# A change to a kernel

A Trainium2 kernel in Tile. Each change is traced through the code before it is run; then its result is given, and at the end why.

## The inputs

From the reference program:

~~~python
D_MODEL = 1024
BATCH = 1
SEQ = 2048
DEPTH = 1
DEC_BATCH = 8
DEC_SEQ = 16
PAST_LEN = 2048
CHUNK = 64
N_META = 16
A_HEADS = 8
A_HEAD_DIM = 64
A_WIDTH = A_HEADS * A_HEAD_DIM
A_DECAY_LORA = 64
A_AAA_LORA = 64
A_GATE_LORA = 128
A_COLS = 3 * A_WIDTH + A_DECAY_LORA + A_AAA_LORA + A_GATE_LORA
B_HEADS = 4
B_HEAD_DIM = 128
B_WIDTH = B_HEADS * B_HEAD_DIM
B_CONV = 4
B_COLS = 4 * B_WIDTH + 2 * B_HEADS
D_MIX = A_WIDTH + B_WIDTH
D_IN = A_COLS + B_COLS
D_FF = 2816
FFN_CONV = 3
RMS_EPS = 1e-6
GN_EPS = 64e-5
kernel_name = "hymba_rwkv7_mlstm_convffn_stream_step"
_first_inputs = setup_inputs
_narrow_inputs = setup_inputs
~~~

The reference program's inputs, by name, type and shape:

~~~text
x_prompt: float32 [1, 2048, 1024]
x_sample: float32 [8, 16, 1024]
state_rwkv_shift: float32 [1, 8, 1792]
state_rwkv_wkv: float32 [1, 8, 8, 64, 64]
state_mlstm_conv: float32 [1, 8, 3, 1024]
state_mlstm_C: float32 [1, 8, 4, 128, 128]
state_mlstm_n: float32 [1, 8, 4, 128]
state_mlstm_m: float32 [1, 8, 4]
state_ffn_conv: float32 [1, 8, 2, 2816]
meta_tokens: float32 [16, 1024]
norm_mix: float32 [1, 1024]
w_in: float32 [1, 1024, 3848]
a_mu: float32 [1, 1792]
a_w0: float32 [1, 512]
a_w2: float32 [1, 64, 512]
a_a0: float32 [1, 512]
a_a2: float32 [1, 64, 512]
a_g2: float32 [1, 128, 512]
a_k_k: float32 [1, 512]
a_k_a: float32 [1, 512]
a_r_k: float32 [1, 512]
a_ln_w: float32 [1, 512]
a_ln_b: float32 [1, 512]
b_conv_w: float32 [1, 4, 1024]
b_conv_b: float32 [1, 1024]
b_i_bias: float32 [1, 4]
b_f_bias: float32 [1, 4]
b_hn_w: float32 [1, 512]
w_out: float32 [1, 1024, 1024]
norm_ffn: float32 [1, 1024]
w_up: float32 [1, 1024, 5632]
ffn_conv_w: float32 [1, 3, 2816]
ffn_conv_b: float32 [1, 2816]
w_down: float32 [1, 2816, 1024]
norm_final: float32 [1024]
~~~

## The kernel

This version passes the check below. Parts that the changes do not touch are left out, as marked.

~~~python
import functools
import itertools
import math
from contextlib import ExitStack, contextmanager
import numpy as np
import concourse.bass as bass
import concourse.tile as tile
from concourse import mybir
from concourse._compat import with_exitstack
F32 = mybir.dt.float32
F32R = mybir.dt.float32r
AF = mybir.ActivationFunctionType
ALU = mybir.AluOpType
PSUM = bass.MemoryType.PSUM
DRAM = bass.MemoryType.DRAM
D = 1024
KD = D // 128
NS, LS = 8, 16
NSAMP = NS * LS
NMETA = 16
SEQ = 2048
NT = NSAMP + NMETA + SEQ
PAD = 48
N0 = 272
NW = 384
SEGS = [(0, N0)] + [(N0 + i * NW, NW) for i in range(5)]
GROUPS = [[0, 1], [2, 3], [4, 5]]
FF = 2816
NFF = FF // 128
CHUNKS = [(0, 5), (5, 10), (10, 14), (14, 18), (18, 22)]
EPS = 1e-6
GN_EPS = 64e-5
NEG = -1.0e30
DK = 128 ** -0.5
CDEC = -0.5 * math.exp(-0.5)
def staggered(segs, lag):
    return [(t - i * lag, g) for t in range(KD + lag * (len(segs) - 1)) for i, g in enumerate(segs) if 0 <= t - i * lag < KD]
PAR = {}
_o = 0
for _n, _w in (("mu", 14), ("w0", 4), ("a0", 4), ("k_k", 4), ("k_a", 4), ("r_k", 4), ("ln_w", 4), ("ln_b", 4),
               ("cw", 32), ("cb", 8), ("hn", 4), ("nm", 8), ("nf", 8), ("nl", 8), ("fw", 66), ("fb", 22)):
    PAR[_n] = (_o, _w)
    _o += _w
NPAR = _o
CT_R, CT_K, CT_V, CT_WA, CT_G, CT_Q2, CT_K2, CT_V2, CT_O2, CT_GATE = 0, 4, 8, 12, 13, 14, 18, 22, 26, 30
def consts():
    c = {}
    p = np.arange(128)
    s, t = p % 64, np.arange(64)
    c["ident"] = np.eye(128)
    c["id64"] = (s[:, None] == t[None]).astype(float)
    st, inc = (s[:, None] < t[None]), (s[:, None] <= t[None])
    blk = (s[:, None] // 16 == t[None] // 16)
    c["msk"] = np.concatenate([st, inc, st & blk, inc & blk], 1)
    lev = []
    for l in (4, 5):
        m = 1 << l
        lev.append((s[:, None] // (2 * m) == t[None] // (2 * m)) & ((s[:, None] // m) % 2 == 0) & ((t[None] // m) % 2 == 1))
    c["lev"] = np.concatenate(lev, 1)
    j = np.arange(128)
    ok = p[:, None] <= j[None]
    oks = ok & (p[:, None] // 16 == j[None] // 16)
    c["mm"] = np.concatenate([np.where(ok, 0.0, NEG), np.where(oks, 0.0, NEG)], 1)
    c["seq8"] = (p[:, None] // 16 == np.arange(8)[None])
    c["seq4"] = (s[:, None] // 16 == np.arange(4)[None])
    c["blk"] = (p[:, None] // 64 == j[None] // 64)
    c["one"] = np.ones((128, 1))
    off, o = {}, 0
    arrs = []
    for k, v in c.items():
        v = np.ascontiguousarray(v, dtype=np.float32)
        off[k] = (o, v.shape[1])
        o += v.shape[1]
        arrs.append(v)
    return np.concatenate(arrs, 1), off
CONST, COFF = consts()
KN = {'at_mt': 'front',
# ... lines 78 to 192 left out
def trunk_kernel(ctx: ExitStack, tc: tile.TileContext, A):
    nc = tc.nc
    V, S, G, T = nc.vector, nc.scalar, nc.gpsimd, nc.tensor
    first = [True]
    def knob(name, default):
        v = KN.get(name, default)
        return KN.get(name + "0", v) if first[0] else v
    @contextmanager
    def rank(stage):
        o = knob(stage, 0)
        tc.cur_priority += o
        yield
        tc.cur_priority -= o
    def ranked(stage):
        def wrap(f):
            @functools.wraps(f)
            def g(*a, **k):
                with rank(stage):
                    return f(*a, **k)
            return g
        return wrap
    turn = {}
    def move(name, out, src, scale=None, eng="S"):
        e = knob(name, eng)
        turn[name] = turn.get(name, 0) + 1
        e = e[turn[name] % len(e)]
        if e == "S":
            if scale is None:
                S.copy(out, src)
            else:
                S.activation(out, src, AF.Copy, scale=scale)
        elif scale is None:
            (V if e == "V" else G).tensor_copy(out, src)
        else:
            (V if e == "V" else G).tensor_scalar(out, src, scale, None, op0=ALU.mult)
    def tt(name, out, a, b, op, eng="G"):
        e = knob(name, eng)
        turn[name] = turn.get(name, 0) + 1
        (V if e[turn[name] % len(e)] == "V" else G).tensor_tensor(out, a, b, op=op)
    cp = ctx.enter_context(tc.tile_pool(name="cp", bufs=1))
    dr = ctx.enter_context(tc.tile_pool(name="dr", bufs=1, space=DRAM))
    wp = ctx.enter_context(tc.tile_pool(name="wp", bufs=1))
    big = ctx.enter_context(tc.tile_pool(name="big", bufs=2))
    cst = cp.tile([128, CONST.shape[1]], F32, name="cst")
    par = cp.tile([128, NPAR], F32, name="par")
    late = []
    def C(n, rows=128):
        o, w = COFF[n]
        return cst[:rows, o:o + w]
    def PR(n, i, w=1):
        o = PAR[n][0]
        return par[:, o + i:o + i + w]
    rsd = cp.tile([128, len(SEGS), 3], F32, name="rsd")
    mhalf = cp.tile([128, 8], F32, name="mhalf")
    V.memset(mhalf, -0.5)
    ident, id64, blk, one = C("ident"), C("id64"), C("blk"), C("one")
    def derived(n, w, op):
        t = cp.tile([128, w], F32, name="d_" + n)
        late.append(lambda: op(t))
        return t
    def half(n):
        w = PAR[n][1]
        return derived(n, w, lambda t: V.tensor_scalar(t, PR(n, 0, w), 0.5, None, op0=ALU.mult))
    w0h, a0h, ka2, kk2, hnh = half("w0"), half("a0"), half("k_a"), half("k_k"), half("hn")
    cwh, cbh, fwh, fbh = half("cw"), half("cb"), half("fw"), half("fb")
    ka1 = derived("ka1", 4, lambda t: V.tensor_scalar(t, ka2, -1.0, 1.0, op0=ALU.mult, op1=ALU.add))
    mu1 = derived("mu1", 14, lambda t: V.tensor_scalar(t, PR("mu", 0, 14), -1.0, 1.0, op0=ALU.mult, op1=ALU.add))
    yd, xd = ([dr.tile([128, KD, n], F32, name=f"{x}d{s}") for s, (_, n) in enumerate(SEGS)] for x in "yx")
    def f32(ap):
        return ap.bitcast(F32)
    def mmd(out, lhsT, rhs, start=True, stop=True):
        for h in (0, 64):
            T.matmul(out[h:h + 64], lhsT[h:h + 64], rhs[h:h + 64], start=start, stop=stop)
    HALF = [slice(0, 64), slice(64, 128)]
    def gemm(ps, pairs, order=0):
        hh, hl, lh = (lambda w: (w[0], w[2])), (lambda w: (w[0], w[3])), (lambda w: (w[1], w[2]))
        if order == 0:
            seq = [f(w) for w in pairs for f in (hh, hl, lh)]
        elif order == 1:
            seq = [f(w) for f in (hh, lh, hl) for w in pairs]
        elif order == 2:
            seq = [f(w) for f in (hh, hl, lh) for w in pairs]
        else:
            seq = [f(w) for w in pairs for f in (hh, lh)] + [hl(w) for w in pairs]
        for i, (w, x) in enumerate(seq):
            T.matmul(ps, w, x, start=i == 0, stop=i == len(seq) - 1)
    def tok_tiles(n):
        return [(o, min(128, n - o)) for o in range(0, n, 128)]
    def rs_pow(ss, rs):
        G.tensor_scalar(rs, ss, 1.0 / D, EPS, op0=ALU.mult, op1=ALU.add)
        G.tensor_tensor(rs, rs, mhalf[:, :3], op=ALU.pow)
    def bcast(ps, rs, n):
        for i, (o, r) in enumerate(tok_tiles(n)):
            T.matmul(ps[:, o:o + r], rs[:r, i:i + 1].to_broadcast([r, 128]), ident[:r, :r], start=True, stop=True)
    def rs_bcast(ps, ss, rs, n):
        rs_pow(ss, rs)
        bcast(ps, rs, n)
    def token_sums(pr, acc, n):
        ss = cp.tile([128, 3], F32, name="tss", tag="tss", bufs=2)
        if n % 128:
            G.memset(ss, 1.0)
        for i, (o, r) in enumerate(tok_tiles(n)):
            T.matmul(pr[:r, i:i + 1], acc[:, o:o + r], one, start=True, stop=True)
        for i, (o, r) in enumerate(tok_tiles(n)):
            V.tensor_copy(ss[:r, i:i + 1], pr[:r, i:i + 1])
        return ss
    def split_acts(name, half, n, src=None, scale=None, raws=None):
        hl = [big.tile([128, KD * NW], F32R, name=name + x, tag=f"big{half % 2}") for x in ("hi", "lo")]
        hi, lo = (t[:, :KD * n].rearrange("p (k t) -> p k t", t=n) for t in hl)
        for k0 in range(0, KD, 2):
            raw = raws[k0 // 2] if raws else wp.tile([128, 2, NW], F32, name="xraw", tag="xraw", bufs=2)
            if src is not None:
                nc.sync.dma_start(raw[:, :, :n], src[:, k0:k0 + 2])
            if scale is not None:
                for j in range(2):
                    scale(raw[:, j, :n], k0 + j)
            S.copy(hi[:, k0:k0 + 2, :n], raw[:, :, :n])
            V.tensor_tensor(lo[:, k0:k0 + 2, :n], raw[:, :, :n], f32(hi[:, k0:k0 + 2, :n]), op=ALU.subtract)
        return hi, lo
    @ranked("lw")
    def load_w(src, cache=None):
        nk = src.shape[1]
        w = wp.tile([128, 2, KD, 128], F32R, name="w", tag="w", bufs=KN.get("b_w", 4))
        hi, lo = w[:, 0], w[:, 1]
        if cache in WC:
            nc.gpsimd.dma_start(w, WC[cache][:])
            return hi, lo
        raw = wp.tile([128, KD, 128], F32, name="wraw", tag="wraw", bufs=2)
        nc.sync.dma_start(raw[:, :nk], src)
        S.copy(hi[:, :nk], raw[:, :nk])
        tt("e_lo", lo[:, :nk], raw[:, :nk], f32(hi[:, :nk]), ALU.subtract, eng="V")
        seen.append(cache)
        if cache is not None and len(seen) > KN.get("wc1", 0):
            WC[cache] = dr.tile([128, 2, KD, 128], F32R, name=f"wc{cache}")
            nc.scalar.dma_start(f32(WC[cache][:]), f32(w))
        return hi, lo
    WC, seen = {}, []
    psp = ctx.enter_context(tc.tile_pool(name="ps", bufs=1, space=PSUM))
    banks = KN.get("ps", {"gm": 2, "a": 1, "m": 1, "iv": 2, "ch": 2})
    def pt(tag, shape=(128, 512)):
        tag = knob("t_" + tag, tag.split("_")[0])
        t = psp.tile([128, 512], F32, name="ps_" + tag, tag=tag, bufs=banks[tag])[:, :math.prod(shape[1:])]
        if len(shape) == 2:
            return t
        return t.rearrange("p (a b) -> p a b", b=shape[2]) if len(shape) == 3 else t.rearrange("p (a b c) -> p a b c", b=shape[2], c=shape[3])
    with ExitStack() as p1:
        pool = lambda n, b, **k: p1.enter_context(tc.tile_pool(name=n, bufs=b, **k))
        kp = pool("kp", 1)
        ep = pool("ep", 1)
        sp = pool("sp", 2)
        stp = pool("stp", 2)
        raws = [ep.tile([128, 2, NW], F32, name="kb", tag="kb", bufs=KN.get("b_kb", 1))]
        ar = ep.tile([128, 2, 2, NW], F32, name="ar", tag="ar", bufs=2)
        raws += [ar[:, 0], ar[:, 1]]
        raws.append(wp.tile([128, 2, NW], F32, name="xraw", tag="xraw", bufs=2))
        for i, raw in enumerate(raws):
            (nc.sync, nc.scalar)[i % 2].dma_start(raw[:, :, :N0], A["xT"][:, 2 * i:2 * i + 2, :N0])
        nc.scalar.dma_start(par, A["par"])
        nc.sync.dma_start(cst, A["cst"])
        for op in late:
            op()
        lw2 = kp.tile([128, 2, 512], F32, name="lw2")
        nc.sync.dma_start(lw2, A["lora"])
        shs = kp.tile([128, 14, 8], F32, name="shs")
        nc.sync.dma_start(shs, A["st_shift"])
        cvs = kp.tile([128, 8, 8, 3], F32, name="cvs")
        nc.sync.dma_start(cvs, A["st_conv"])
        ns0 = kp.tile([128, 4, 8], F32, name="ns0")
        nc.sync.dma_start(ns0, A["st_n"])
        gb = kp.tile([4, 10], F32, name="gb")
        nc.sync.dma_start(gb, A["gb"])
        so_sh = kp.tile([128, 14, 9], F32, name="so_sh")
        so_cv = kp.tile([128, 8, 9, 3], F32, name="so_cv")
        so_m = kp.tile([4, 9], F32, name="so_m")
        h_sh = kp.tile([128, 14], F32, name="h_sh")
        h_cv = kp.tile([128, 8, 3], F32, name="h_cv")
        mp = kp.tile([4, 1], F32, name="mp")
        V.memset(mp, 0.0)
        s0 = [big.tile([128, KD * NW], F32, name=f"s0{i}", tag="big1") for i in range(2)]
        cns2 = [t[:, 0:1056].rearrange("p (q e) -> p q e", e=132) for t in s0]
        zs2 = [t[:, 1056:1568].rearrange("p (q d) -> p q d", d=64) for t in s0]
        uv0 = s0[0][:, 1568:2080].rearrange("p (a q d) -> p a q d", a=2, d=64)
        sz2 = [t[:, 2080:2336].rearrange("p (i t) -> p i t", i=2) for t in s0]
        cq = s0[0][:, 2336:2464]
        qn = s0[0][:, 2464:2592]
        ve = s0[1][:, 2336:2336 + 516].rearrange("p (q e) -> p q e", e=129)
        zrow = kp.tile([4, 1], F32, name="zrow")
        V.memset(zrow, 0.0)
        stk = kp.tile([128, NW], F32, name="stk")
        V.memset(stk, 0.0)
        ngs = kp.tile([128, NW], F32, name="ngs")
        Z = []
        CN = []
        for u in range(4):
            z = stp.tile([128, 64], F32, name=f"z{u}")
            V.memset(z, 0.0)
            Z.append(z)
            cn = stp.tile([128, 132], F32, name=f"cn{u}")
            V.memset(cn, 0.0)
            CN.append(cn)
        def build_h0():
            n = SEGS[0][1]
            acc = et("gg")
            for k in range(KD):
                q = et(("rm", "km", "vm")[k % 3]) if k else acc
                S.activation(q[:, :n], raws[k // 2][:, k % 2, :n], AF.Square)
                if k:
                    V.tensor_tensor(acc[:, :n], acc[:, :n], q[:, :n], op=ALU.add)
            ss = sp.tile([128, 3], F32, name="ss")
            rs = sp.tile([128, 3], F32, name="rs")
            G.memset(ss, 1.0)
            pr, tt = pt("m"), tok_tiles(n)
            for i, (o, r) in enumerate(tt):
                T.matmul(pr[:r, i:i + 1], acc[:, o:o + r], one, start=True, stop=True)
            for i, (o, r) in enumerate(tt):
                V.tensor_copy(ss[:r, i:i + 1], pr[:r, i:i + 1])
            rb = pt("m")
            rs_bcast(rb, ss, rs, n)
            return split_acts("h", 0, n, None, lambda r, k: V.scalar_tensor_tensor(
                r, r, PR("nm", k), rb[:, :n], op0=ALU.mult, op1=ALU.mult), raws)
        @ranked("bh")
        def build_h(s):
            c0, n = SEGS[s]
            tt = tok_tiles(n)
            ss = sp.tile([128, 3], F32, name="ss")
            rs = sp.tile([128, 3], F32, name="rs")
            if n % 128:
                G.memset(ss, 1.0)
            for i, (o, r) in enumerate(tt):
                xt = wp.tile([128, D], F32, name="xt", tag="wraw", bufs=2)
# ... lines 423 to 428 left out
        def proj(w, h, s):
            n = SEGS[s][1]
            p = pt("gm")
            gemm(p[:, :n], [(w[0][:, k], w[1][:, k], h[0][:, k, :n], h[1][:, k, :n]) for k in range(KD)], KN.get("g1", 0))
            return p
        def et(tag, w=NW, bufs=2):
            return ep.tile([128, w], F32, name=tag, tag=tag, bufs=bufs)
        def mcols(s):
            return 320 if s == 0 else NW
        @ranked("rproj")
        def shifted(w, h, s, ct, out):
            n = SEGS[s][1]
            p = proj(w, h, s)
            pb = et("pb", 388, 2)
            last = s == len(SEGS) - 1
            parts = []
            if s == 0:
                sm = pb[:, :136].rearrange("p (s t) -> p s t", t=17)
                V.memset(pb[:, 136:136 + 49], 0.0)
                S.copy(sm[:, :, 1:17], p[:, :128].rearrange("p (s t) -> p s t", t=16))
                S.copy(pb[:, 185:329], p[:, 128:N0])
                G.tensor_copy(sm[:, :, 0:1], shs[:, ct, :].rearrange("p (s o) -> p s o", o=1))
                G.tensor_copy(so_sh[:, ct, 0:8].rearrange("p (s o) -> p s o", o=1), sm[:, :, 16:17])
                G.tensor_copy(h_sh[:, ct:ct + 1], pb[:, 328:329])
                o3 = out[:, :128].rearrange("p (s t) -> p s t", t=16)
                parts = [(sm[:, :, 1:17], sm[:, :, 0:16], o3), (pb[:, 137:329], pb[:, 136:328], out[:, 128:320])]
            else:
                move("e_pb", pb[:, 1:1 + n], p[:, :n])
                G.tensor_copy(pb[:, 0:1], h_sh[:, ct:ct + 1])
                dst = so_sh[:, ct, 8:9] if last else h_sh[:, ct:ct + 1]
                G.tensor_copy(dst, pb[:, n:n + 1])
                parts = [(pb[:, 1:1 + n], pb[:, 0:n], out[:, :n])]
            for cur, prev, o in parts:
                move("e_mu", o, cur, mu1[:, ct:ct + 1])
                V.scalar_tensor_tensor(o, prev, PR("mu", ct), o, op0=ALU.mult, op1=ALU.add)
        def eparts(s):
            return [(0, 8, 16, 0), (128, 3, 64, 136)] if s == 0 else [(0, 6, 64, 0)]
        @ranked("gate")
        def gates(w, h, s):
            n, m = SEGS[s][1], mcols(s)
            p = proj(w, h, s)
            li, lf, b, ga, gB = (et(t, NW, 1)[0:4] for t in ("th", "ta", "cs", "bf", "sq"))
            ng = ngs[32 * (s % 2):32 * (s % 2) + 4]
            blks = [(0, 8, 16), (128, 3, 64)] if s == 0 else [(0, 3, 128)]
            if s == 0:
                cols = [((0, 128), (0, 128)), ((128, N0), (176, 320))]
# ... lines 475 to 477 left out
            for (a0, a1), (b0, b1) in cols:
                S.activation(li[:, b0:b1], p[0:4, a0:a1], AF.Identity, bias=gb[:, 0:1])
                S.activation(lf[:, b0:b1], p[32:36, a0:a1], AF.Identity, bias=gb[:, 1:2])
                S.activation(ga[:, b0:b1], lf[:, b0:b1], AF.Abs)
                S.activation(ga[:, b0:b1], ga[:, b0:b1], AF.Exp, scale=-1.0)
                S.activation(ga[:, b0:b1], ga[:, b0:b1], AF.Ln, bias=1.0)
                V.scalar_tensor_tensor(lf[:, b0:b1], lf[:, b0:b1], 0.0, ga[:, b0:b1], op0=ALU.min, op1=ALU.subtract)
            if s == 0:
# ... lines 486 to 493 left out
            decs = sp.tile([4, 11], F32, name="decs")
            m0t = sp.tile([4, 4], F32, name="m0t")
            di = 0
            for o, nb, bl in blks:
# ... lines 498 to 503 left out
                else:
# ... lines 505 to 508 left out
                    if s == len(SEGS) - 1:
                        V.tensor_copy(so_m[:, 8:9], m0t[:, 3:4])
                m0b = m0.unsqueeze(2).to_broadcast([4, nb, bl])
                V.tensor_tensor(w3(ga), w3(ga), m0b, op=ALU.max)
                gl = end(ga)
                V.tensor_tensor(decs[:, di:di + nb], m0, gl, op=ALU.subtract)
                V.tensor_tensor(w3(gB), w3(g), gl.unsqueeze(2).to_broadcast([4, nb, bl]), op=ALU.subtract)
                S.activation(w3(stk[32:36]), w3(gB), AF.Exp)
                V.tensor_tensor(w3(gB), m0b, w3(ga), op=ALU.subtract)
                S.activation(w3(stk[64:68]), w3(gB), AF.Exp)
                di += nb
            S.activation(decs[:, :di], decs[:, :di], AF.Exp)
            V.tensor_tensor(gB[:, :m], b[:, :m], ga[:, :m], op=ALU.add)
            S.activation(stk[96:100, :m], gB[:, :m], AF.Exp, scale=-1.0)
            V.tensor_scalar(ng[:, :m], ga[:, :m], -1.0, None, op0=ALU.mult)
            tm = ep.tile([128, 4, 4, 4], F32, name="g_tm", tag="g_tm", bufs=2)
            for i, (o, L, _) in enumerate(mchunks(s)):
                q = pt("m")
                if L == 128:
                    T.transpose(q[:, :128], stk[:, o:o + L], ident)
                else:
                    T.matmul(q[:L, :128], stk[:, o:o + L], ident, start=True, stop=True)
                q4 = q[:L, :128].rearrange("p (k e) -> p k e", e=32)[:, :, 0:4]
                S.copy(tm[:L, i], q4)
                V.tensor_scalar(tm[:L, i, 1], tm[:L, i, 1], DK, None, op0=ALU.mult)
            q = pt("m")
            dec = ep.tile([128, 4, 11], F32, name="g_dec", tag="g_dec", bufs=2)
# ... lines 536 to 539 left out
        def mchunks(s):
            return [(0, 128, 1), (128, 64, 0), (192, 64, 0), (256, 64, 0)] if s == 0 else [(i * 128, 128, 0) for i in range(3)]
        def store_y(u, s, y):
            n = SEGS[s][1]
            if s == 0:
                nc.sync.dma_start(yd[s][:, u, 0:128], y[:, 0:128])
                nc.sync.dma_start(yd[s][:, u, 128:N0], y[:, 176:320])
            else:
                nc.sync.dma_start(yd[s][:, u], y[:, :n])
        @ranked("front")
        def rwkv(u, s, ws, h, lo1, lo2):
            m = mcols(s)
            rm, km, vm = et("rm"), et("km"), et("vm")
            for w, ct, o in ((ws[1], CT_K + u, km), (ws[0], CT_R + u, rm), (ws[2], CT_V + u, vm)):
                shifted(w, h, s, ct, o)
            us = slice(u * 128, (u + 1) * 128)
            pw = pt("gm")
            T.matmul(pw[:, :m], lw2[0:64, 0, us], lo1[0:64, :m], start=True, stop=True)
            th = et("th", NW, KN.get("b_th", 1))
            S.activation(th[:, :m], pw[:, :m], AF.Tanh, bias=w0h[:, u:u + 1], scale=0.5)
            pa = pt("gm")
            T.matmul(pa[:, :m], lw2[64:128, 0, us], lo1[64:128, :m], start=True, stop=True)
            ta = et("ta", NW, KN.get("b_ta", 1))
            S.activation(ta[:, :m], pa[:, :m], AF.Tanh, bias=a0h[:, u:u + 1], scale=0.5)
            pg = pt("gm")
            T.matmul(pg[:, :m], lw2[:, 1, us], lo2[:, :m], start=True, stop=True)
            gg = et("gg")
            move("e_gg", gg[:, :m], pg[:, :m])
            parts = eparts(s)
            def ev(t, p, a):
                o, nb, bl, eo = p
                return t[:, eo:eo + nb * (bl + 1)].rearrange("p (b t) -> p b t", t=bl + 1)[:, :, a:a + bl]
            def cv(t, p):
                o, nb, bl, eo = p
                return t[:, o:o + nb * bl].rearrange("p (b t) -> p b t", t=bl)
            V.tensor_scalar(th[:, :m], th[:, :m], CDEC, CDEC, op0=ALU.mult, op1=ALU.add)
            cs = et("cs", NW, KN.get("b_cs", 1))
            e1 = et("e1", 392, 1)
            for p in parts:
                o, nb, bl, eo = p
# ... lines 580 to 585 left out
            pls = sp.tile([128, 11], F32, name="pls", tag="pls", bufs=3)
# ... lines 587 to 595 left out
            kb = ep.tile([128, 2, NW], F32, name="kb", tag="kb", bufs=KN.get("b_kb", 1))
            ar = ep.tile([128, 2, 2, NW], F32, name="ar", tag="ar", bufs=2)
# ... lines 598 to 612 left out
            r2 = sp.tile([128, 6], F32, name="r2")
# ... lines 614 to 624 left out
            ad = dr.tile([6, 128, 16], F32, name=f"ad{u}_{s}")
            cm = sp.tile([128, 6, 16], F32, name="cm", tag="cm", bufs=1)
            SC, SG = {}, {}
            with rank("score"):
                for cg in cgroups:
# ... lines 630 to 637 left out
                    sc = sp.tile([128, 2, 384], F32, name="scs", tag="scs", bufs=KN.get("b_scs", 6))
                    for i, c in enumerate(cg):
                        V.scalar_tensor_tensor(sc[:, i, 0:128], psS[:, i, 0], r2[:, c:c + 1], mk, op0=ALU.mult, op1=ALU.mult)
                    dg = sp.tile([128, 2, 4, 16], F32, name="dg", tag="dg", bufs=1)
# ... lines 642 to 669 left out
            with rank("inv"):
                bt = sp.tile([48, 16, 16], F32, name="bt", tag="bt", bufs=1)
                nc.sync.dma_start(ad[:nch].rearrange("c p j -> p c j"), cm[:, :nch])
                nc.sync.dma_start(bt[:nb].rearrange("q i j -> q (i j)"), ad[:nch].rearrange("c (g i) j -> (c g) (i j)", i=16))
                tb = sp.tile([48, 2, 16, 16], F32, name="tb", tag="tb", bufs=1)
                tmp = sp.tile([48, 64], F32, name="ttmp", tag="ttmp", bufs=1)
# ... lines 676 to 684 left out
                td = dr.tile([2, nb, 256], F32, name=f"td{u}_{s}")
                nc.sync.dma_start(td[:].rearrange("a q e -> q a e"), tb[:nb].rearrange("p a i j -> p a (i j)"))
                ct = sp.tile([128, 2 * nch, 16], F32, name="ct", tag="ct", bufs=1)
                nc.sync.dma_start(ct, td[:].rearrange("a (c g) (i j) -> (g i) (a c) j", g=8, j=16))
                TAg = []
                for cg in cgroups:
                    TA = sp.tile([128, 2, 2, 64], F32, name="TA", tag="TA", bufs=KN.get("b_TA", 4))
# ... lines 692 to 698 left out
            def chain():
                st = sp.tile([128, 6, 6], F32, name="bst")
                mv = sp.tile([128, 6, 2], F32, name="bmv")
                yn = et("yn", NW, KN.get("b_yn", 2))
                def sb(t, h):
                    return t[:, :, 64:320 if h else 192].rearrange("p c (j e) -> p c j e", j=2)[:, :, :, 0:64]
                @ranked("lev")
                def levels(cg, TA):
                    k, c0 = len(cg), cg[0]
                    if s > 0 or c0 > 0:
                        cL = sp.tile([128, 2, 2, 64], F32, name="cL", tag="cL", bufs=KN.get("b_cL", 2))
# ... lines 710 to 712 left out
                        for l in range(2):
# ... lines 714 to 716 left out
                            wv = sp.tile([128, 2, 64], F32, name="wv", tag="wv")
# ... lines 718 to 730 left out
                for gi, cg in enumerate(cgroups):
                    levels(cg, TAg[gi])
                    smp = s == 0 and cg[0] == 0
                    for i, c in enumerate(cg):
# ... lines 735 to 751 left out
                        else:
# ... lines 753 to 756 left out
                            zf = sp.tile([128, 64], F32, name="zf", tag="zf")
                            move("e_zf", zf, Z[u], pl)
                            zn = stp.tile([128, 64], F32, name=f"z{u}")
# ... lines 760 to 775 left out
            def post(st, mv, yn):
                rs = sp.tile([128, 6], F32, name="brs")
# ... lines 778 to 798 left out
        def conv4(w, h, s, j, out):
            n = SEGS[s][1]
            p = proj(w, h, s)
            pb = et("pb", 388, 2)
            if s == 0:
                sm = pb[:, :152].rearrange("p (s t) -> p s t", t=19)
                V.memset(pb[:, 152:203], 0.0)
                S.copy(sm[:, :, 3:19], p[:, :128].rearrange("p (s t) -> p s t", t=16))
                S.copy(pb[:, 203:347], p[:, 128:N0])
                G.tensor_copy(sm[:, :, 0:3], cvs[:, j])
                G.tensor_copy(so_cv[:, j, 0:8], sm[:, :, 16:19])
                G.tensor_copy(h_cv[:, j], pb[:, 344:347])
                parts = [(lambda i: sm[:, :, i:i + 16], out[:, :128].rearrange("p (s t) -> p s t", t=16)),
                         (lambda i: pb[:, 152 + i:344 + i], out[:, 128:320])]
            else:
                move("e_cpb", pb[:, 3:3 + n], p[:, :n])
                G.tensor_copy(pb[:, 0:3], h_cv[:, j])
                dst = so_cv[:, j, 8] if s == len(SEGS) - 1 else h_cv[:, j]
                G.tensor_copy(dst, pb[:, n:n + 3])
                parts = [(lambda i: pb[:, i:i + n], out[:, :n])]
            m = mcols(s)
            ac = et("th", NW, KN.get("b_th", 1))
            for view, o in parts:
                av = ac[:, :128].rearrange("p (s t) -> p s t", t=16) if (s == 0 and len(view(0).shape) == 3) else (ac[:, 128:320] if s == 0 else ac[:, :n])
# ... lines 823 to 829 left out
        def mlstm(hd, s, ws, h, gt):
# ... lines 831 to 848 left out
            nd = ep.tile([128, 4, 132], F32, name="nd", tag="nd", bufs=1)
            ss = sp.tile([128, 4], F32, name="mss")
            for i, (o, L, smp) in enumerate(chs):
                cc = slice(o, o + L)
                psT = pt("m_T", (128, 2, 128))
                for j, src in enumerate((vs, ks)):
                    if L == 128:
                        T.transpose(psT[:, j], src[:, cc], ident)
                    else:
                        T.matmul(psT[:L, j], src[:, cc], ident, start=True, stop=True)
                vt = sp.tile([128, 132], F32, name="vt", tag="vt")
                G.memset(vt[:, 128:129], 1.0)
                move("e_vt", vt[:L, :128], psT[:L, 0])
                kw = sp.tile([128, 128], F32, name="kw", tag="kw")
                move("e_kw", kw[:L], psT[:L, 1], tm[:L, i, 1, hd:hd + 1])
                psS = pt("m_S", (128, 2, 128))
                T.matmul(psS[:L, 0, :L], ks[:, cc], qs[:, cc], start=True, stop=True)
                T.matmul(psS[:L, 1, :L], ident[32 * (s % 2):32 * (s % 2) + 4, 32 * (s % 2) + hd:32 * (s % 2) + hd + 1].to_broadcast([4, L]), ng[:, cc], start=True, stop=True)
                wv = sp.tile([128, 128], F32, name="mw", tag="mw")
                mk = C("mm")[:L, 128:128 + L] if smp else C("mm")[:L, 0:L]
                V.scalar_tensor_tensor(wv[:L, :L], psS[:L, 1, :L], tm[:L, i, 0, hd:hd + 1], mk, op0=ALU.add, op1=ALU.min)
                S.activation(wv[:L, :L], wv[:L, :L], AF.Exp)
                V.scalar_tensor_tensor(wv[:L, :L], psS[:L, 0, :L], DK, wv[:L, :L], op0=ALU.mult, op1=ALU.mult)
                if smp:
                    cns = cns2[hd % 2]
                    nc.sync.dma_start(cns[:, :, :128], A["st_C"][hd])
                    G.tensor_copy(cns[:, :, 128:129], ns0[:, hd].unsqueeze(2))
                    V.tensor_tensor(qn.rearrange("p (q t) -> p q t", t=16), qs[:, cc].rearrange("p (q t) -> p q t", t=16),
                                    ns0[:, hd].unsqueeze(2).to_broadcast([128, 8, 16]), op=ALU.mult)
                    psq = pt("m_q")
                    for q in range(8):
# ... lines 880 to 888 left out
                ti = sp.tile([128, 132], F32, name="ti", tag="ti")
# ... lines 890 to 903 left out
                else:
# ... lines 905 to 907 left out
                    cn = stp.tile([128, 132], F32, name=f"cn{hd}")
# ... lines 909 to 911 left out
            def tail():
                fb = sp.tile([128, 4, 3], F32, name="mfb")
# ... lines 914 to 937 left out
        def out_proj(s, ds):
            n = SEGS[s][1]
            for d in ds:
                if d % 2 == 0:
                    xo = wp.tile([128, 2, NW], F32, name="xraw", tag="xraw", bufs=2)
# ... lines 943 to 948 left out
                if d % 2:
                    nc.sync.dma_start(xd[s][:, d - 1:d + 1], xo[:, :, :n])
                    S.activation(xo[:, :, :n], xo[:, :, :n], AF.Square)
                    if d == 1:
                        acc = ys["acc"] = kp.tile([128, NW], F32, name="oacc", tag="oacc", bufs=1)
# ... lines 954 to 960 left out
        def ffn_acts(s):
            n = SEGS[s][1]
            rb = pt("gm")
            bcast(rb, rsd[:, s], n)
            return split_acts("h2", s, n, xd[s], lambda r, k: V.scalar_tensor_tensor(
                r, r, PR("nf", k), rb[:, :n], op0=ALU.mult, op1=ALU.mult))
        slots = [(s, u, u) for s in range(len(SEGS)) for u in range(4)]
        slots = slots[:-2] + [(5, 2, None), (5, 3, 2), (5, None, 3)]
        pend = mt = None
        H = {}
        h = build_h0()
        todo = {}
        def at(place):
            for key in ("mt", "post"):
                if place == KN.get("at_op", "end") and key == "mt" and u is not None and s:
                    k = KN.get("op_n", (0, 4, 4, 0))
                    if k[u]:
                        out_proj(s - 1, range(sum(k[:u]), sum(k[:u + 1])))
                if key in todo and KN.get("at_" + key, {"mt": "front", "post": "chain"}[key]) == place:
                    todo.pop(key)()
        for s, u, hd in slots:
# ... lines 982 to 986 left out
            if u == 0:
                m = mcols(s)
                with rank("lora"):
                    lo1 = et("lo1", NW, 1)
                    shifted(load_w(A["w_in"][CT_WA], CT_WA), h, s, CT_WA, lo1)
                    S.activation(lo1[0:64, :m], lo1[0:64, :m], AF.Tanh)
                    lo2 = et("lo2", NW, 1)
                    shifted(load_w(A["w_in"][CT_G], CT_G), h, s, CT_G, lo2)
                    S.activation(lo2[:, :m], lo2[:, :m], AF.Tanh, scale=0.5)
                    V.tensor_scalar(lo2[:, :m], lo2[:, :m], 0.5, 0.5, op0=ALU.mult, op1=ALU.add)
            if u is not None:
                pend = rwkv(u, s, [load_w(A["w_in"][c + u], c + u) for c in (CT_R, CT_K, CT_V)], h, lo1, lo2)
            if u == 0 and KN.get("gate_first", 0) == 0:
                gt = gates(load_w(A["w_in"][CT_GATE], CT_GATE), h, s)
            at("front")
            if hd is not None:
                mt = mlstm(hd, s, [load_w(A["w_in"][c + hd], c + hd) for c in (CT_Q2, CT_K2, CT_V2, CT_O2)], h, gt)
            else:
                mt = None
# ... lines 1006 to 1028 left out
        nc.scalar.dma_start(A["o_shift"], so_sh)
        nc.scalar.dma_start(A["o_conv"], so_cv)
        nc.scalar.dma_start(A["o_m"], so_m)
    with ExitStack() as p2:
        pool = lambda n, b, **k: p2.enter_context(tc.tile_pool(name=n, bufs=b, **k))
        kp = pool("kp2", 1)
        accp = pool("acc", 4)
        gp = pool("gp", 1)
        ep = pool("ep2", 2)
        sp = pool("sp2", 2)
        rings = {x: itertools.cycle([t for t in y for _ in range(banks[t])]) for x, y in (("up", ("gm", "a")), ("dn", ("iv", "m")), ("rb", ("ch",)))}
        def pt2(use):
            return pt(next(rings[use]), (128, NW))
        fst = kp.tile([128, NFF, 8, 2], F32, name="fst")
        nc.scalar.dma_start(fst, A["st_ffn"])
        h_f = kp.tile([128, NFF, 2], F32, name="h_f")
        so_ffn = kp.tile([128, NFF, 9, 2], F32, name="so_ffn")
        @ranked("sqs")
        def square_sum(acc, src, k, n):
            if k == 0:
                S.activation(acc[:, :n], src, AF.Square)
                return
            q = ep.tile([128, NW], F32, name="nsq", tag="nsq")
            S.activation(q[:, :n], src, AF.Square)
            (V if k == KD - 1 else G).tensor_tensor(acc[:, :n], acc[:, :n], q[:, :n], op=ALU.add)
        @ranked("rstd")
        def rstd(acc, n):
            ss = token_sums(pt2("rb"), acc, n)
            rs = sp.tile([128, 3], F32, name="rs")
            rb = pt2("rb")
            rs_bcast(rb, ss, rs, n)
            return rb[:, :n]
        def mm(tag, w, x, n):
            p = pt2(tag)
            gemm(p[:, :n], [(w[0][:, i], w[1][:, i], xh, xl) for i, (xh, xl) in enumerate(x)], KN.get("g2", 0))
            return p[:, :n]
        def kparts(h, n):
            return [(h[0][:, k, :n], h[1][:, k, :n]) for k in range(KD)]
        CM = max(b - a for a, b in CHUNKS)
        X, Q = {}, {}
        def mix(s):
            c0, n = SEGS[s]
            X[s] = accp.tile([128, KD, NW], F32, name="x2", tag="x2")
            nc.scalar.dma_start(X[s][:, :, :n], xd[s][:] if s < len(SEGS) - 1 else A["xT"][:, :, c0:c0 + n])
            Q[s] = ep.tile([128, NW], F32, name="nacc", tag="nacc", bufs=3)
        def last_out():
            s = len(SEGS) - 1
            n = SEGS[s][1]
            y = split_acts("y", 0, n, yd[s])
            for d in range(KD):
                p = mm("dn", load_w(A["w_out"][d], ("o", d)), kparts(y, n), n)
                V.tensor_tensor(X[s][:, d, :n], X[s][:, d, :n], p, op=ALU.add)
                square_sum(Q[s], X[s][:, d, :n], d, n)
        def norm(s):
            n = SEGS[s][1]
            if s < len(SEGS) - 1:
                rb = pt2("rb")[:, :n]
                bcast(rb, rsd[:, s], n)
            else:
                rb = rstd(Q[s], n)
                Q[s] = ep.tile([128, NW], F32, name="nacc", tag="nacc", bufs=3)
            H[s] = split_acts("h2", s, n, None, lambda r, k: V.scalar_tensor_tensor(
                r, X[s][:, k, :n], PR("nf", k), rb, op0=ALU.mult, op1=ALU.mult))
        for g, segs in enumerate(GROUPS):
# ... lines 1093 to 1095 left out
            for f0, f1 in CHUNKS:
                gl = {}
                for f in range(f0, f1):
                    wu, wg = load_w(A["w_up"][f]), load_w(A["w_up"][NFF + f])
                    for s in segs:
                        n = SEGS[s][1]
                        pu = mm("up", wu, kparts(H[s], n), n)
                        pg = mm("up", wg, kparts(H[s], n), n)
                        ub = ep.tile([128, 388], F32, name="ub", tag="ub")
                        ac = ep.tile([128, NW], F32, name="ac", tag="ac")
                        if s == 0:
                            sm = ub[:, :144].rearrange("p (s t) -> p s t", t=18)
                            V.memset(ub[:, 144:146], 0.0)
                            S.copy(sm[:, :, 2:18], pu[:, :128].rearrange("p (s t) -> p s t", t=16))
                            S.copy(ub[:, 146:290], pu[:, 128:N0])
                            G.tensor_copy(sm[:, :, 0:2], fst[:, f])
                            G.tensor_copy(so_ffn[:, f, 0:8], sm[:, :, 16:18])
                            G.tensor_copy(h_f[:, f], ub[:, 288:290])
                            parts = [(lambda i: sm[:, :, i:i + 16], ac[:, :128].rearrange("p (s t) -> p s t", t=16)),
                                     (lambda i: ub[:, 144 + i:288 + i], ac[:, 128:N0])]
                        else:
                            move("e_ub", ub[:, 2:2 + n], pu)
                            G.tensor_copy(ub[:, 0:2], h_f[:, f])
                            dst = so_ffn[:, f, 8] if s == len(SEGS) - 1 else h_f[:, f]
                            G.tensor_copy(dst, ub[:, n:n + 2])
                            parts = [(lambda i: ub[:, i:i + n], ac[:, :n])]
                        for view, av in parts:
                            V.tensor_scalar(av, view(2), fwh[:, 44 + f:45 + f], fbh[:, f:f + 1], op0=ALU.mult, op1=ALU.add)
                            for i in (1, 0):
                                V.scalar_tensor_tensor(av, view(i), fwh[:, i * 22 + f:i * 22 + f + 1], av, op0=ALU.mult, op1=ALU.add)
                        th = ep.tile([128, NW], F32, name="fth", tag="fth")
# ... lines 1127 to 1129 left out
                        gh = gp.tile([128, NW], F32R, name="gh", tag="g", bufs=4 * CM + 6)
                        gw = gp.tile([128, NW], F32R, name="gw", tag="g", bufs=4 * CM + 6)
# ... lines 1132 to 1141 left out
                W = {}
# ... lines 1143 to 1154 left out
                    V.scalar_tensor_tensor(X[s][:, k, :n], X[s][:, k, :n], PR("nl", k), rb, op0=ALU.mult, op1=ALU.mult)
# ... lines 1156 to 1158 left out
_OUTS = {"o_y": (128, KD, NT), "o_shift": (128, 14, 9), "o_conv": (128, 8, 9, 3), "o_m": (4, 9),
# ... lines 1160 to 1167 left out
    def vec(v):
        return v.reshape(-1, 128).T
# ... lines 1170 to 1178 left out
    def tiles(w):
        return w.reshape(w.shape[0] // 128, 128, w.shape[1] // 128, 128).transpose(2, 1, 0, 3)
    a["w_in"] = tiles(w)
# ... lines 1182 to 1184 left out
    lora = np.zeros((128, 2, 512), np.float32)
# ... lines 1186 to 1213 left out
    return tuple(np.ascontiguousarray(v) for v in r)
def kernel(**inputs):
# ... lines 1216 to 1220 left out
    for name, a in layout(inputs).items():
        arrays[f"in_{name}_dram"] = a
        aps[name] = nc.dram_tensor(f"in_{name}_dram", a.shape, F32, kind="ExternalInput").ap()
    for name, shape in _OUTS.items():
        aps[name] = nc.dram_tensor(f"out_{name}_dram", shape, F32, kind="ExternalOutput").ap()
# ... lines 1226 to 1230 left out
~~~

## The check

Each version is built for the chip and then run in the instruction-level simulator with its race detector on. The run must end, and the outputs must be finite and agree with the reference within bounds. A version can fail by a data race, a semaphore race, a deadlock, NaN or inf, wrong values, a read of memory that it has not written, or a refusal by the build. The simulator fills memory that was never written with NaN and refuses most reads of bytes that still belong to an earlier tile. Tile gives a tile its slot at its first write; tiles of one tag take their slots in the order in which the code first writes them, while other ready work may be reordered; a deadlock over slots is found when the kernel is built.

## Change 1, to the kernel above

~~~diff
--- before.py
+++ after.py
@@ -42,6 +42,7 @@
     PAR[_n] = (_o, _w)
     _o += _w
 NPAR = _o
+NPAR1 = PAR["nl"][0]
 CT_R, CT_K, CT_V, CT_WA, CT_G, CT_Q2, CT_K2, CT_V2, CT_O2, CT_GATE = 0, 4, 8, 12, 13, 14, 18, 22, 26, 30
 def consts():
     c = {}
@@ -63,6 +64,7 @@
     c["mm"] = np.concatenate([np.where(ok, 0.0, NEG), np.where(oks, 0.0, NEG)], 1)
     c["seq8"] = (p[:, None] // 16 == np.arange(8)[None])
     c["seq4"] = (s[:, None] // 16 == np.arange(4)[None])
+    c["sel"] = (p[:, None] % 32 == np.arange(4)[None])
     c["blk"] = (p[:, None] // 64 == j[None] // 64)
     c["one"] = np.ones((128, 1))
     off, o = {}, 0
@@ -234,14 +236,14 @@
     wp = ctx.enter_context(tc.tile_pool(name="wp", bufs=1))
     big = ctx.enter_context(tc.tile_pool(name="big", bufs=2))
     cst = cp.tile([128, CONST.shape[1]], F32, name="cst")
-    par = cp.tile([128, NPAR], F32, name="par")
+    par = [cp.tile([128, NPAR1], F32, name="par")]
     late = []
     def C(n, rows=128):
         o, w = COFF[n]
         return cst[:rows, o:o + w]
     def PR(n, i, w=1):
-        o = PAR[n][0]
-        return par[:, o + i:o + i + w]
+        o = PAR[n][0] + i
+        return par[0][:, o:o + w] if o < NPAR1 else par[1][:, o - NPAR1:o - NPAR1 + w]
     rsd = cp.tile([128, len(SEGS), 3], F32, name="rsd")
     mhalf = cp.tile([128, 8], F32, name="mhalf")
     V.memset(mhalf, -0.5)
@@ -254,7 +256,7 @@
         w = PAR[n][1]
         return derived(n, w, lambda t: V.tensor_scalar(t, PR(n, 0, w), 0.5, None, op0=ALU.mult))
     w0h, a0h, ka2, kk2, hnh = half("w0"), half("a0"), half("k_a"), half("k_k"), half("hn")
-    cwh, cbh, fwh, fbh = half("cw"), half("cb"), half("fw"), half("fb")
+    cwh, cbh = half("cw"), half("cb")
     ka1 = derived("ka1", 4, lambda t: V.tensor_scalar(t, ka2, -1.0, 1.0, op0=ALU.mult, op1=ALU.add))
     mu1 = derived("mu1", 14, lambda t: V.tensor_scalar(t, PR("mu", 0, 14), -1.0, 1.0, op0=ALU.mult, op1=ALU.add))
     yd, xd = ([dr.tile([128, KD, n], F32, name=f"{x}d{s}") for s, (_, n) in enumerate(SEGS)] for x in "yx")
@@ -347,22 +349,32 @@
         raws.append(wp.tile([128, 2, NW], F32, name="xraw", tag="xraw", bufs=2))
         for i, raw in enumerate(raws):
             (nc.sync, nc.scalar)[i % 2].dma_start(raw[:, :, :N0], A["xT"][:, 2 * i:2 * i + 2, :N0])
-        nc.scalar.dma_start(par, A["par"])
+        nc.scalar.dma_start(par[0], A["par"][:, :NPAR1])
         nc.sync.dma_start(cst, A["cst"])
         for op in late:
             op()
-        lw2 = kp.tile([128, 2, 512], F32, name="lw2")
-        nc.sync.dma_start(lw2, A["lora"])
-        shs = kp.tile([128, 14, 8], F32, name="shs")
-        nc.sync.dma_start(shs, A["st_shift"])
-        cvs = kp.tile([128, 8, 8, 3], F32, name="cvs")
-        nc.sync.dma_start(cvs, A["st_conv"])
+        LW = [dr.tile([128, 2, 2, 128], F32R, name=f"lw{u}") for u in range(4)]
+        def load_lora(u, s):
+            t = ep.tile([128, 2, 2, 128], F32R, name="lwr", tag="lwr", bufs=1)
+            if s:
+                nc.sync.dma_start(f32(t), f32(LW[u][:]))
+                return t
+            for i in range(2):
+                S.copy(t[:, 0, i], lw2[i][u])
+                V.tensor_tensor(t[:, 1, i], lw2[i][u], f32(t[:, 0, i]), op=ALU.subtract)
+            nc.scalar.dma_start(f32(LW[u][:]), f32(t))
+            return t
+        def lora2(ps, wt, i, rows, x, m):
+            for j, (a, b) in enumerate(((0, 0), (0, 1), (1, 0))):
+                T.matmul(ps[:, :m], wt[rows, a, i], x[b][rows, :m], start=j == 0, stop=j == 2)
+        so_sh = kp.tile([128, 14, 9], F32, name="so_sh")
+        nc.sync.dma_start(so_sh[:, :, 0:8], A["st_shift"])
+        so_cv = kp.tile([128, 8, 9, 3], F32, name="so_cv")
+        nc.sync.dma_start(so_cv[:, :, 0:8], A["st_conv"])
         ns0 = kp.tile([128, 4, 8], F32, name="ns0")
         nc.sync.dma_start(ns0, A["st_n"])
         gb = kp.tile([4, 10], F32, name="gb")
         nc.sync.dma_start(gb, A["gb"])
-        so_sh = kp.tile([128, 14, 9], F32, name="so_sh")
-        so_cv = kp.tile([128, 8, 9, 3], F32, name="so_cv")
         so_m = kp.tile([4, 9], F32, name="so_m")
         h_sh = kp.tile([128, 14], F32, name="h_sh")
         h_cv = kp.tile([128, 8, 3], F32, name="h_cv")
@@ -376,11 +388,19 @@
         cq = s0[0][:, 2336:2464]
         qn = s0[0][:, 2464:2592]
         ve = s0[1][:, 2336:2336 + 516].rearrange("p (q e) -> p q e", e=129)
+        lw2 = [[s0[1][:, 1568 + u * 128:1696 + u * 128] for u in range(4)],
+               [s0[0][:, 2592 + u * 128:2720 + u * 128] for u in range(3)] + [s0[1][:, 2852:2980]]]
+        for i in range(2):
+            for u in range(4):
+                nc.sync.dma_start(lw2[i][u], A["lora"][:, i, u * 128:u * 128 + 128])
         zrow = kp.tile([4, 1], F32, name="zrow")
         V.memset(zrow, 0.0)
         stk = kp.tile([128, NW], F32, name="stk")
         V.memset(stk, 0.0)
-        ngs = kp.tile([128, NW], F32, name="ngs")
+        ngs = kp.tile([128, NW], F32R, name="ngs")
+        V.memset(f32(ngs), 0.0)
+        sel = kp.tile([128, 4], F32R, name="selr")
+        V.tensor_copy(sel, C("sel"))
         Z = []
         CN = []
         for u in range(4):
@@ -447,7 +467,7 @@
                 V.memset(pb[:, 136:136 + 49], 0.0)
                 S.copy(sm[:, :, 1:17], p[:, :128].rearrange("p (s t) -> p s t", t=16))
                 S.copy(pb[:, 185:329], p[:, 128:N0])
-                G.tensor_copy(sm[:, :, 0:1], shs[:, ct, :].rearrange("p (s o) -> p s o", o=1))
+                G.tensor_copy(sm[:, :, 0:1], so_sh[:, ct, 0:8].rearrange("p (s o) -> p s o", o=1))
                 G.tensor_copy(so_sh[:, ct, 0:8].rearrange("p (s o) -> p s o", o=1), sm[:, :, 16:17])
                 G.tensor_copy(h_sh[:, ct:ct + 1], pb[:, 328:329])
                 o3 = out[:, :128].rearrange("p (s t) -> p s t", t=16)
@@ -468,7 +488,7 @@
             n, m = SEGS[s][1], mcols(s)
             p = proj(w, h, s)
             li, lf, b, ga, gB = (et(t, NW, 1)[0:4] for t in ("th", "ta", "cs", "bf", "sq"))
-            ng = ngs[32 * (s % 2):32 * (s % 2) + 4]
+            ng = ngs[HALF[s % 2]]
             blks = [(0, 8, 16), (128, 3, 64)] if s == 0 else [(0, 3, 128)]
             if s == 0:
                 cols = [((0, 128), (0, 128)), ((128, N0), (176, 320))]
@@ -520,7 +540,8 @@
             S.activation(decs[:, :di], decs[:, :di], AF.Exp)
             V.tensor_tensor(gB[:, :m], b[:, :m], ga[:, :m], op=ALU.add)
             S.activation(stk[96:100, :m], gB[:, :m], AF.Exp, scale=-1.0)
-            V.tensor_scalar(ng[:, :m], ga[:, :m], -1.0, None, op0=ALU.mult)
+            V.tensor_scalar(ng[0:4, :m], ga[:, :m], -1.0, None, op0=ALU.mult)
+            V.scalar_tensor_tensor(ng[32:36, :m], ga[:, :m], -1.0, f32(ng[0:4, :m]), op0=ALU.mult, op1=ALU.subtract)
             tm = ep.tile([128, 4, 4, 4], F32, name="g_tm", tag="g_tm", bufs=2)
             for i, (o, L, _) in enumerate(mchunks(s)):
                 q = pt("m")
@@ -553,16 +574,17 @@
             for w, ct, o in ((ws[1], CT_K + u, km), (ws[0], CT_R + u, rm), (ws[2], CT_V + u, vm)):
                 shifted(w, h, s, ct, o)
             us = slice(u * 128, (u + 1) * 128)
+            wt = load_lora(u, s)
             pw = pt("gm")
-            T.matmul(pw[:, :m], lw2[0:64, 0, us], lo1[0:64, :m], start=True, stop=True)
+            lora2(pw, wt, 0, HALF[0], lo1, m)
             th = et("th", NW, KN.get("b_th", 1))
             S.activation(th[:, :m], pw[:, :m], AF.Tanh, bias=w0h[:, u:u + 1], scale=0.5)
             pa = pt("gm")
-            T.matmul(pa[:, :m], lw2[64:128, 0, us], lo1[64:128, :m], start=True, stop=True)
+            lora2(pa, wt, 0, HALF[1], lo1, m)
             ta = et("ta", NW, KN.get("b_ta", 1))
             S.activation(ta[:, :m], pa[:, :m], AF.Tanh, bias=a0h[:, u:u + 1], scale=0.5)
             pg = pt("gm")
-            T.matmul(pg[:, :m], lw2[:, 1, us], lo2[:, :m], start=True, stop=True)
+            lora2(pg, wt, 1, slice(0, 128), lo2, m)
             gg = et("gg")
             move("e_gg", gg[:, :m], pg[:, :m])
             parts = eparts(s)
@@ -805,7 +827,7 @@
                 V.memset(pb[:, 152:203], 0.0)
                 S.copy(sm[:, :, 3:19], p[:, :128].rearrange("p (s t) -> p s t", t=16))
                 S.copy(pb[:, 203:347], p[:, 128:N0])
-                G.tensor_copy(sm[:, :, 0:3], cvs[:, j])
+                G.tensor_copy(sm[:, :, 0:3], so_cv[:, j, 0:8])
                 G.tensor_copy(so_cv[:, j, 0:8], sm[:, :, 16:19])
                 G.tensor_copy(h_cv[:, j], pb[:, 344:347])
                 parts = [(lambda i: sm[:, :, i:i + 16], out[:, :128].rearrange("p (s t) -> p s t", t=16)),
@@ -863,7 +885,7 @@
                 move("e_kw", kw[:L], psT[:L, 1], tm[:L, i, 1, hd:hd + 1])
                 psS = pt("m_S", (128, 2, 128))
                 T.matmul(psS[:L, 0, :L], ks[:, cc], qs[:, cc], start=True, stop=True)
-                T.matmul(psS[:L, 1, :L], ident[32 * (s % 2):32 * (s % 2) + 4, 32 * (s % 2) + hd:32 * (s % 2) + hd + 1].to_broadcast([4, L]), ng[:, cc], start=True, stop=True)
+                T.matmul(psS[:L, 1, :L], sel[HALF[s % 2], hd:hd + 1].to_broadcast([64, L]), ng[:, cc], start=True, stop=True)
                 wv = sp.tile([128, 128], F32, name="mw", tag="mw")
                 mk = C("mm")[:L, 128:128 + L] if smp else C("mm")[:L, 0:L]
                 V.scalar_tensor_tensor(wv[:L, :L], psS[:L, 1, :L], tm[:L, i, 0, hd:hd + 1], mk, op0=ALU.add, op1=ALU.min)
@@ -964,6 +986,11 @@
             bcast(rb, rsd[:, s], n)
             return split_acts("h2", s, n, xd[s], lambda r, k: V.scalar_tensor_tensor(
                 r, r, PR("nf", k), rb[:, :n], op0=ALU.mult, op1=ALU.mult))
+        def parts_of(name, x, m):
+            hl = [ep.tile([128, NW], F32R, name=name + str(i), tag=name + str(i), bufs=1) for i in range(2)]
+            S.copy(hl[0][:, :m], x[:, :m])
+            V.tensor_tensor(hl[1][:, :m], x[:, :m], f32(hl[0][:, :m]), op=ALU.subtract)
+            return hl
         slots = [(s, u, u) for s in range(len(SEGS)) for u in range(4)]
         slots = slots[:-2] + [(5, 2, None), (5, 3, 2), (5, None, 3)]
         pend = mt = None
@@ -987,13 +1014,15 @@
             if u == 0:
                 m = mcols(s)
                 with rank("lora"):
-                    lo1 = et("lo1", NW, 1)
-                    shifted(load_w(A["w_in"][CT_WA], CT_WA), h, s, CT_WA, lo1)
-                    S.activation(lo1[0:64, :m], lo1[0:64, :m], AF.Tanh)
-                    lo2 = et("lo2", NW, 1)
-                    shifted(load_w(A["w_in"][CT_G], CT_G), h, s, CT_G, lo2)
-                    S.activation(lo2[:, :m], lo2[:, :m], AF.Tanh, scale=0.5)
-                    V.tensor_scalar(lo2[:, :m], lo2[:, :m], 0.5, 0.5, op0=ALU.mult, op1=ALU.add)
+                    lx = et("sq", NW, 1)
+                    shifted(load_w(A["w_in"][CT_WA], CT_WA), h, s, CT_WA, lx)
+                    S.activation(lx[0:64, :m], lx[0:64, :m], AF.Tanh)
+                    lo1 = parts_of("lo1", lx, m)
+                    lx = et("sq", NW, 1)
+                    shifted(load_w(A["w_in"][CT_G], CT_G), h, s, CT_G, lx)
+                    S.activation(lx[:, :m], lx[:, :m], AF.Tanh, scale=0.5)
+                    V.tensor_scalar(lx[:, :m], lx[:, :m], 0.5, 0.5, op0=ALU.mult, op1=ALU.add)
+                    lo2 = parts_of("lo2", lx, m)
             if u is not None:
                 pend = rwkv(u, s, [load_w(A["w_in"][c + u], c + u) for c in (CT_R, CT_K, CT_V)], h, lo1, lo2)
             if u == 0 and KN.get("gate_first", 0) == 0:
@@ -1039,10 +1068,15 @@
         rings = {x: itertools.cycle([t for t in y for _ in range(banks[t])]) for x, y in (("up", ("gm", "a")), ("dn", ("iv", "m")), ("rb", ("ch",)))}
         def pt2(use):
             return pt(next(rings[use]), (128, NW))
-        fst = kp.tile([128, NFF, 8, 2], F32, name="fst")
-        nc.scalar.dma_start(fst, A["st_ffn"])
+        par.append(kp.tile([128, NPAR - NPAR1], F32, name="par2"))
+        nc.scalar.dma_start(par[1], A["par"][:, NPAR1:])
+        fwh = kp.tile([128, 66], F32, name="fwh")
+        fbh = kp.tile([128, 22], F32, name="fbh")
+        for t, n in ((fwh, "fw"), (fbh, "fb")):
+            V.tensor_scalar(t, PR(n, 0, PAR[n][1]), 0.5, None, op0=ALU.mult)
         h_f = kp.tile([128, NFF, 2], F32, name="h_f")
         so_ffn = kp.tile([128, NFF, 9, 2], F32, name="so_ffn")
+        nc.scalar.dma_start(so_ffn[:, :, 0:8], A["st_ffn"])
         @ranked("sqs")
         def square_sum(acc, src, k, n):
             if k == 0:
@@ -1108,7 +1142,7 @@
                             V.memset(ub[:, 144:146], 0.0)
                             S.copy(sm[:, :, 2:18], pu[:, :128].rearrange("p (s t) -> p s t", t=16))
                             S.copy(ub[:, 146:290], pu[:, 128:N0])
-                            G.tensor_copy(sm[:, :, 0:2], fst[:, f])
+                            G.tensor_copy(sm[:, :, 0:2], so_ffn[:, f, 0:8])
                             G.tensor_copy(so_ffn[:, f, 0:8], sm[:, :, 16:18])
                             G.tensor_copy(h_f[:, f], ub[:, 288:290])
                             parts = [(lambda i: sm[:, :, i:i + 16], ac[:, :128].rearrange("p (s t) -> p s t", t=16)),
~~~

### Trace

1. The diff, hunk by hunk.
   - `NPAR1 = PAR["nl"][0]` splits the parameter table. `c["sel"]` adds four constant columns.
   - `par` becomes a list and `PR` chooses the half. `fwh` and `fbh` move to phase two.
   - `lw2`, `shs` and `cvs` go. `LW` (DRAM), `load_lora` (tag `lwr`, one buffer) and `lora2` come. `so_sh` and `so_cv` are preloaded.
   - `lw2` becomes slices of `s0`. `ngs` becomes F32R and is zeroed. `selr` is added.
   - `shifted` and `conv4` read old state from `so_sh` and `so_cv`.
   - `gates` takes `ng` as a 64-row half and writes two pieces of it.
   - `rwkv` uses three F32R matmuls per LoRA product, and `mlstm` uses `sel` over 64 rows.
   - `lo1` and `lo2` become hi/lo pairs made from `lx` (tag `sq`).
   - Phase two loads `par[1]` and preloads `so_ffn` in place of `fst`.

2. Parameter split. The widths before `nl` are 14 + 7·4 + 32 + 8 + 4 + 8 + 8 = 102, so `NPAR1` = 102 and `NPAR` = 198. `fw` starts at 110, which is column 8 of `par[1]`, and `fb` at 176, which is column 74 and ends at 96. No range straddles the cut. In the printed code `nl`, `fw` and `fb` are read only after `par.append`. The `late` operations that remain use `par[0]`. This closes.

3. In-place state. The load `so_sh[:, :, 0:8]` has shape 14×8, as `shs` had. At s = 0 each `ct` is read into `sm[:, :, 0:1]` and only then overwritten from `sm[:, :, 16:17]`. Tile orders the two through the accesses to `so_sh`. `so_cv` (8×8×3) and `so_ffn` (22×8×2) follow the same pattern. Column 8 is written at the last segment before the output DMA. No old value is lost.

4. Does `lw2` overlap another view of `s0`?
   - In `s0[0]` the older views end at 2592, and three slices fill 2592 to 2976.
   - In `s0[1]`, 1568 to 2080 is free because `uv0` uses only `s0[0]`. `ve` ends at 2852, and the last slice is 2852 to 2980.
   - Each tile has 3072 columns, so everything fits.
   - The last `lw2` read is in `rwkv(3, 0)`, before the sample states that `mlstm(3, 0)` uses in those tiles. The next occupant of `big1` has to wait for those reads.

5. `load_lora` by trips.
   - At s = 0, u = 0, ScalarE writes `t[:, 0, i]`, VectorE writes the difference into `t[:, 1, i]`, and a DMA saves both.
   - At s = 1 the saved `LW[0]` comes back, and likewise through s = 5, u = 3. Every `LW[u]` was written at s = 0.
   - The one `lwr` slot is released after three groups of three matmuls, none of which needs the next `lwr`.
   - The reload writes `f32(t)` while the matmul reads F32R. The bytes are unchanged and already rounded. The cached `load_w` path instead reloads through GpSimd into an F32R destination. Whether the builder accepts the float32-written bytes as F32R operands is not settled by the printed lines; the same question applies to the memset through `f32(ngs)`. The Trainium skill does not say.

6. LoRA operands. `lora2` forms hi·hi, hi·lo and lo·hi with `start` on j = 0 and `stop` on j = 2. Rows 0–63 go to `pw` and rows 64–127 to `pa`, which are separate PSUM tiles. `parts_of` reads `lx[:, :m]`, with m = 320 at s = 0; `shifted` wrote 0:128 and 128:320, so all of it was written. The second `lx` on the single `sq` slot waits for the first `parts_of`, which comes earlier and needs nothing from the second. No cycle appears.

7. Space, per partition.
   - Added: lo pairs 3072, `lwr` 2048, `sel` twice 16, in all 5152 bytes.
   - Removed: `lw2` 4096, `shs` 448, `cvs` 768, `par` tail 384, `fwh` and `fbh` 352, in all 6048 bytes.
   - Phase one shrinks by 896 bytes. Phase two removes 1408 bytes and adds 736.

8. The `sel` matmul. For hd = 2 in half 0, `sel` is one on rows 2 and 34. `ng` holds the hi part on row 2 and the remainder on row 34; `sel` is zero on the rest of the half, whose unwritten rows are zero from the memset. Half 1 selects rows 66 and 98. The sum is −ga, so the values are right.

9. The added VectorE instruction: `V.scalar_tensor_tensor(ng[32:36, :m], ga[:, :m], -1.0, f32(ng[0:4, :m]), ...)`. Where do its two tensor inputs start?
   - `ga` is `et("bf", NW, 1)[0:4]`, so partition 0 in every segment.
   - At s = 0, `ng` is `ngs[0:64]`. The inputs start at 0 and 0, and the output at 32, which is fine.
   - At s = 1, `HALF[1]` gives `ng[0:4]` start partition 64. The inputs start at 0 and 64, both in SBUF. Segments 3 and 5 repeat this.
   - The old line was a `tensor_scalar` with one tensor input, so only its output moved.

10. Is that pair legal? The Trainium skill's VectorE page states that the compiler back end compares the start partitions of the SBUF inputs of `scalar_tensor_tensor` and refuses the instruction with NCC_IBIR297 when they differ. The exception concerns pointer scalars in PSUM; here the scalar is the immediate −1.0. Tile's waiting behind such instructions addresses the hang hazard, not the operand rule. The loop over `slots` is unrolled Python, so segments 1, 3 and 5 are emitted on every build. The partly omitted lines of `gates` do not touch the printed `ga` binding or this call.

11. Weighing. State reuse, `s0` packing, slots, space and the arithmetic of the split all close. The instruction in step 9 breaks a stated rule regardless of schedule and is met at build time, before any simulated value. The F32R reload of step 5 is a weaker second doubt, also about the build. What remains uncertain is whether this build applies the back end's comparison, since Tile has handling for such pairs. The forecast is a refusal at s = 1 for inputs on partitions 0 and 64.

Verdict before the run: the build refuses it (chance of passing: 32 in 100).

### Result

The version passed the check. It also gave the right result on a Trainium2 chip.

## Why change 1 passed

A near version was refused by the build:

~~~text
ValueError: Not enough space for pool "stp" with 6.25 kb per partition, max_allocated=0 in MemoryType.SB. There was 5.375 kb per partition left
  Pool allocated at kernel.py:341
  line 1256, in kernel: trunk_kernel(tc, aps)
~~~

From that version to this one:

~~~diff
--- before.py
+++ after.py
@@ -355,12 +355,14 @@
             op()
         LW = [dr.tile([128, 2, 2, 128], F32R, name=f"lw{u}") for u in range(4)]
-        def prepare_lora():
-            for u in range(4):
-                lw2 = sp.tile([128, 2, 128], F32, name="lw2", tag="TA", bufs=KN.get("b_TA", 4))
-                nc.sync.dma_start(lw2, A["lora"][:, :, u * 128:u * 128 + 128])
-                t = ep.tile([128, 2, 2, 128], F32R, name="lwr", tag="lwr", bufs=2)
-                S.copy(t[:, 0], lw2)
-                V.tensor_tensor(t[:, 1], lw2, f32(t[:, 0]), op=ALU.subtract)
-                nc.scalar.dma_start(f32(LW[u][:]), f32(t))
+        def load_lora(u, s):
+            t = ep.tile([128, 2, 2, 128], F32R, name="lwr", tag="lwr", bufs=1)
+            if s:
+                nc.sync.dma_start(f32(t), f32(LW[u][:]))
+                return t
+            for i in range(2):
+                S.copy(t[:, 0, i], lw2[i][u])
+                V.tensor_tensor(t[:, 1, i], lw2[i][u], f32(t[:, 0, i]), op=ALU.subtract)
+            nc.scalar.dma_start(f32(LW[u][:]), f32(t))
+            return t
         def lora2(ps, wt, i, rows, x, m):
             for j, (a, b) in enumerate(((0, 0), (0, 1), (1, 0))):
@@ -387,4 +389,9 @@
         qn = s0[0][:, 2464:2592]
         ve = s0[1][:, 2336:2336 + 516].rearrange("p (q e) -> p q e", e=129)
+        lw2 = [[s0[1][:, 1568 + u * 128:1696 + u * 128] for u in range(4)],
+               [s0[0][:, 2592 + u * 128:2720 + u * 128] for u in range(3)] + [s0[1][:, 2852:2980]]]
+        for i in range(2):
+            for u in range(4):
+                nc.sync.dma_start(lw2[i][u], A["lora"][:, i, u * 128:u * 128 + 128])
         zrow = kp.tile([4, 1], F32, name="zrow")
         V.memset(zrow, 0.0)
@@ -568,6 +575,5 @@
                 shifted(w, h, s, ct, o)
             us = slice(u * 128, (u + 1) * 128)
-            wt = ep.tile([128, 2, 2, 128], F32R, name="lwr", tag="lwr", bufs=2)
-            nc.sync.dma_start(f32(wt), f32(LW[u][:]))
+            wt = load_lora(u, s)
             pw = pt("gm")
             lora2(pw, wt, 0, HALF[0], lo1, m)
@@ -992,5 +998,4 @@
         h = build_h0()
         todo = {}
-        prepare_lora()
         def at(place):
             for key in ("mt", "post"):
~~~

Space in phase one is the tightest place. The near version declared `tag="lwr", bufs=2`; one `[128, 2, 2, 128]` tile takes 2·2·128·4 = 2048 bytes per partition. Its message says pool `stp` needed 6.25 kb with 5.375 kb left, a shortfall of 0.875 kb.

The 6.25 kb agrees with the code: per `u`, `z` is 256 bytes and `cn` 528, which is 544 when padded to a multiple of 32; with that padding, four pairs in two buffers make 6400 bytes.

The present line `t = ep.tile([128, 2, 2, 128], F32R, name="lwr", tag="lwr", bufs=1)` returns 2 kb, leaving about 7.375 kb for that pool. One slot suffices because each use ends with its three `lora2` calls. The raw weights moved from tag `TA`, whose 1024-byte tiles they matched, into free columns of `s0`, so that move costs nothing. The deciding rule, that pools must fit the partition, comes from the message.

Two other lines matter. `V.memset(f32(ngs), 0.0)` keeps unwritten rows out of the 64-row `sel` product. `nc.sync.dma_start(f32(t), f32(LW[u][:]))` views both sides as float32; the Trainium skill's DMA page says a float32r destination always casts, and casts are GpSimd-only.

The trace in hindsight. Step 10 went wrong: "this call" with inputs on partitions 0 and 64 was judged likely to be refused with NCC_IBIR297. The VectorE page does state that comparison for `scalar_tensor_tensor`, but the result disagrees: this build accepted the line and the chip gave the right values. The step assumed without checking that this build applies it. Tile's handling, which makes later VectorE instructions that can hang wait, presupposes that such an instruction is legal to emit. Step 10 named that handling and set it aside, and step 11 kept the refusal first despite naming the doubt.

Step 5 left the float32-view reload open. The run accepts it, and the printed `f32(...)` on both sides answers the cast question. Step 7's totals recount correctly (5152 and 6048 bytes, unpadded); a second `lwr` slot would have turned the 896-byte saving into growth of 1152, which the step did not say. Steps 4 and 8 hold.

To carry over. When a change adds a rotating tag to a nearly full phase, count bytes times `bufs` against what it removes. Two SBUF inputs of a VectorE instruction in different quadrants are not by themselves a refusal under Tile, as this build and chip run show.
